# A change to a kernel

A Trainium2 kernel in raw Bass. Each change is traced through the code before it is run; then its result is given, and at the end why.

## The inputs

From the reference program:

~~~python
D_MODEL = 1024
BATCH = 1
SEQ = 256
DEPTH = 2
HY_WIDTH = 768
HY_EMB = 33
HY_FFN = 64
HY_FAST_DECAY_PCT = 0.3
HY_SLOW_DECAY_PCT = 1.5
HY_TARGET = 1e-2
HEAD_DIM = 64
ATT_GROUPS = ((128, 1), (512, 4), (2048, 16))
HEADS_PER_GROUP = 4
N_HEADS = HEADS_PER_GROUP * len(ATT_GROUPS)
ATT_WIDTH = N_HEADS * HEAD_DIM
ATT_OUT = HEADS_PER_GROUP * HEAD_DIM
ROPE_THETA = 10000.0
N_BRANCHES = 2
IN_SPLITS = (3 * HY_WIDTH, ATT_WIDTH, ATT_WIDTH, ATT_WIDTH, D_MODEL, D_MODEL)
IN_COLS = sum(IN_SPLITS)
N_EXPERTS = 16
N_GROUPS = 4
EXPERTS_PER_GROUP = N_EXPERTS // N_GROUPS
TOP_K = 2
D_EXPERT = 512
NORM_EPS = 1e-6
MASK_VALUE = -1e30
kernel_name = "hybrid_hyena_dilated_attn_grouped_moe_encoder"
_drawn_inputs = setup_inputs
def setup_inputs(seed: int = 0) -> dict:
    key = jax.random.key(seed)
    ks = iter(jax.random.split(key, 32))
    def nrm(shape, scale):
        return jax.random.normal(next(ks), shape, jnp.float32) * scale
    D, E, F = D_MODEL, N_EXPERTS, D_EXPERT
    C3 = 3 * HY_WIDTH
    return {
        "x": nrm((BATCH, SEQ, D), 1.0),
        "c": nrm((BATCH, D), 1.0),
        "norm1_g": 1.0 + nrm((DEPTH, D), 0.02),
        "norm2_g": 1.0 + nrm((DEPTH, D), 0.02),
        "w_ada": nrm((DEPTH, D, 6 * D), D ** -0.5),
        "b_ada": nrm((DEPTH, 6 * D), 0.02),
        "w_in": nrm((DEPTH, D, IN_COLS), D ** -0.5),
        "w_sc": nrm((DEPTH, 3, C3), 3 ** -0.5),
        "b_sc": nrm((DEPTH, C3), 0.02),
        "hf_w1": nrm((DEPTH, HY_EMB, HY_FFN), HY_EMB ** -0.5),
        "hf_b1": nrm((DEPTH, HY_FFN), 0.1),
        "hf_w2": nrm((DEPTH, HY_FFN, HY_FFN), HY_FFN ** -0.5),
        "hf_b2": nrm((DEPTH, HY_FFN), 0.1),
        "hf_w3": nrm((DEPTH, HY_FFN, HY_FFN), HY_FFN ** -0.5),
        "hf_b3": nrm((DEPTH, HY_FFN), 0.1),
        "hf_w4": nrm((DEPTH, HY_FFN, 2 * HY_WIDTH), 0.01),
        "hf_freq": 1.0 + nrm((DEPTH, HY_FFN), 0.01),
        "hy_bias": nrm((DEPTH, HY_WIDTH), 0.5),
        "w_br_h": nrm((DEPTH, HY_WIDTH, D), HY_WIDTH ** -0.5),
        "w_br_a": nrm((DEPTH, ATT_OUT, D), ATT_OUT ** -0.5),
        "w_out": nrm((DEPTH, D, D), D ** -0.5),
        "router_w": nrm((D, E), D ** -0.5),
        "router_bias": nrm((E,), 0.01),
        "moe_w1": nrm((DEPTH, E, D, F), D ** -0.5),
        "moe_w3": nrm((DEPTH, E, D, F), D ** -0.5),
        "moe_w2": nrm((DEPTH, E, F, D), F ** -0.5),
        "final_g": 1.0 + nrm((D,), 0.02),
    }
def setup_inputs(seed=0):
    import zlib
    import numpy as np
    out = dict(_drawn_inputs(seed))
    spreads = {}
    factors = {'hf_freq': 8.0, 'final_g': 2.796}
    for name, (base, spread) in spreads.items():
        noise = np.random.default_rng([zlib.crc32(name.encode()), seed]).standard_normal(out[name].shape)
        drawn = base * np.exp(spread * noise) if base else spread * noise
        out[name] = __import__('jax').numpy.asarray(drawn.astype(out[name].dtype))
    for name, factor in factors.items():
        out[name] = (out[name] * factor).astype(out[name].dtype)
    return out
~~~

## The kernel

This version passes the check below. Parts that the changes do not touch are left out, as marked.

~~~python
from collections import deque
from contextlib import ExitStack
import numpy as np
import concourse.bass as bass
from concourse import mybir
F32 = mybir.dt.float32
I32 = mybir.dt.int32
ALU = mybir.AluOpType
ACT = mybir.ActivationFunctionType
AX = mybir.AxisListType
P = 128
D = 1024
# ... lines 13 to 15 left out
ND = D // P
# ... lines 17 to 21 left out
HD = 64
# ... lines 23 to 51 left out
W = 512
# ... lines 53 to 167 left out
def trunk_kernel(nc, t, out):
    with ExitStack() as ctx:
# ... lines 170 to 188 left out
        g1b = wide[:, 2 * 8 * W - D:2 * 8 * W]
# ... lines 190 to 268 left out
        mT = xn[:, :, :].rearrange("p t d -> p (t d)").rearrange("p (k n) -> p k n", k=ND)
        mtmp = region(W)
# ... lines 271 to 309 left out
        fing = g1b
        def hw4(l, b, n):
            rows = slice(l * FFN, (l + 1) * FFN)
# ... lines 313 to 317 left out
        bank = [ctx.enter_context(nc.psum_tensor(f"bank{i}", [P, 512], F32)) for i in range(8)]
# ... lines 319 to 356 left out
        v_chain = sem("v_chain")
# ... lines 358 to 409 left out
        p_wo = sem("p_wo")
        v_wo = sem("v_wo")
# ... lines 412 to 437 left out
        a_actT = sem("a_actT")
        p_selT = sem("p_selT")
        a_selT = sem("a_selT")
        p_down = sem("p_down")
        p_half = sem("p_half")
        v_yS = sem("v_yS")
        p_sc = sem("p_sc")
        v_acc = sem("v_acc")
        def spill_sems(tag):
            return {n: sem(f"{n}_{tag}") for n in (
                "x_in", "x_sel", "x_hg", "x_ahg", "x_vhg", "x_up", "x_sil", "x_act", "x_turn", "x_aturn",
                "x_down", "x_yS", "x_sc", "x_acc")}
        spill = [spill_sems(L) for L in range(DEPTH)]
        def head(L):
            yield from (("ada", b) for b in range(N_EARLY) if L == 0)
            for b in range(8):
                yield "in", b
                if N_EARLY + b < N_LATE:
                    yield "ada", N_EARLY + b
            yield from (("in", 8), ("in", IN_A), ("ada", N_LATE), ("ada", N_LATE + 1), ("in", IN_A + 1))
            for b in range(2):
                if L + 1 < DEPTH:
                    yield "next", b
                yield "brh", b
            for b in range(2):
                if L + 1 < DEPTH:
                    yield "next", 2 + b
                yield "in", IN_A + 2 + b
            yield from (("bra", 0), ("out", 0), ("out", 1))
        loads = []
        for L in range(DEPTH):
            loads += [(L,) + key + (None,) for key in head(L)]
            loads += [(L, "moe", (s, m, e), h) for s in range(STEPS) for m in range(3) for h in range(2)
                      for e in range(max(TILES[s]) + 1)]
        plan = {}
        def place_blocks():
            landings = [0] * len(halves)
            free = [(u, None) for u in range(EXTRA)]
            for key in loads:
                L, kind, b, half = key
                if kind == "moe":
                    if (b, half) == ((0, 0, 0), 0):
                        free = [(u, None) for u in (TABLE, EXTRA, EXTRA + 1, EXTRA + 2)]\
                            + [f for f in free if f[0] < EXTRA] + [(EXTRA + 3, None)]
                        if L + 1 == DEPTH:
                            free.insert(12, (ROWS, None))
                    if (b, half) == ((0, 1, 0), 0):
                        free.append((TAIL, None))
                    u, old = free.pop(0)
                    while (L, u) in LAST and b[0] > LAST[L, u]:
                        u, old = free.pop(0)
                    plan[key] = halves[u], u, landings[u] + 16, [old]
                    free.append((u, key))
                else:
                    at = {u: i for i, (u, _) in enumerate(free)}
                    r = min((r for r in range(RING) if 2 * r in at and 2 * r + 1 in at),
                            key=lambda r: max(at[2 * r], at[2 * r + 1]))
                    olds = [free[at[2 * r + h]][1] for h in range(2)]
                    free = [f for f in free if f[0] // 2 != r]
                    u = 2 * r
                    plan[key] = ring[r], u, landings[u] + 16, olds[:1] if olds[0] == olds[1] else olds
                    free += [(u, key), (u + 1, key)]
                landings[u] += 16
        place_blocks()
        def slot(L, kind, b, half=None):
            space, u, value, _ = plan[L, kind, b, half]
            return space, slot_in[u], value
        def released(L, kind, b, half):
            if kind == "ada":
                return (p_ada, b + 1) if L == 0 and b < N_EARLY else (v_ada, L * N_ADA + b + 1)
            if kind == "next":
                return v_ada, (L + 1) * N_ADA + b + 1
            if kind == "in":
                if b < 4:
                    return p_u, L * NSC + 4 * b + 4
                if b < 7:
                    return p_qk, L * 6 + 2 * b - 7
                return (p_v, L * 3 + (1, 3)[b - 7]) if b < IN_A else (p_gate, L * 8 + 2 * (b - IN_A) + 2)
            if kind == "brh":
                return p_br, L * 8 + 2 * b + 2
# ... lines 518 to 524 stand in the diff
            return (p_up, (L * STEPS + s) * 2 + 1 + m) if m < 2 else (p_down, (L * STEPS + s + 1) * 2)
        def acc(L, n):
            if N_EARLY <= n < N_LATE:
                return acc_main[n % 2]
            return (acc_next if L or n >= N_LATE else acc_start)[n % 2]
        def rate_bank(l, n):
            return filter_bank(l, n) if l else bank[1 + n]
        def spectra_after(L, c):
            u = 2 * (c - FILTER_C)
            return range(u, u + 2) if L == 0 and c >= FILTER_C and u < 8 else ()
        def taps_after(L, c):
            return range(4 + 2 * c, 6 + 2 * c) if L == 0 and c < 2 else ()
        def nyquist_after(L, c):
            return L == 0 and c == FILTER_C + 4
        def taps_in(L, s, spot):
            return range(4 * spot, 4 * spot + 4) if L + 1 < DEPTH and s == TAPS_STEP else ()
        def spectra_in(L, s, spot):
            return range(4 * spot, 4 * spot + 4) if L + 1 < DEPTH and s == SPECTRA_STEP else ()
        def nyquist_in(L, s):
            return L + 1 < DEPTH and s == SPECTRA_STEP + 1
        def filter_bank(L, n):
            return bank[(5, 4 if L else 7)[n]]
        s_settled = sem("s_settled")
        v_ss = sem("v_ss")
        v_rs = sem("v_rs")
        a_xn1 = sem("a_xn1")
        def settle(eng):
            eng.sem_inc(s_settled, 1)
        block = ctx.enter_context(nc.Block())
        @block.sync
        def _(sp):
            sp.dma_start(zpos[0:EMB, :], t["zpos"]).then_inc(s_mlp, 16)
            sp.dma_start(hw1[:, :, :], t["hf_w1"].rearrange("l k n -> k l n")).then_inc(s_mlp, 16)
            for n, name in ((0, "hf_b1"), (3, "hf_freq")):
                sp.dma_start(hrow[n:n + 1, :], t[name].rearrange("(a l) n -> a (l n)", a=1)).then_inc(s_mlp, 16)
            for n in range(2):
                sp.dma_start(rates[32 * n:32 * n + 1, :], t["decay"][n:n + 1, :]).then_inc(s_rates, 16)
            for L, kind, b, half in loads:
                _, u, _, olds = plan[L, kind, b, half]
                dst, landing, _ = slot(L, kind, b, half)
                for old in olds:
                    if old:
                        done, value = released(*old)
                        sp.wait_ge(done, value)
                    elif u == TABLE:
                        sp.wait_ge(p_br, L * 8 + 1)
                    elif u == ROWS:
                        sp.wait_ge(p_br, L * 8 + 8)
                    elif u == TAIL:
                        sp.wait_ge(v_sel, L * STEPS + 2)
                    elif u == EXTRA + 3:
                        sp.wait_ge(v_wo, (L + 1) * 4)
                    elif u >= EXTRA:
                        sp.wait_ge(p_br, L * 8 + 4)
                if kind == "bra":
                    sp.dma_start(dst[:, 0:2 * D].rearrange("p (k f) -> p k f", f=D),
                                 t["w_br_a"][L, :, :].rearrange("(k p) f -> p k f", p=P)).then_inc(landing, 16)
                elif kind == "brh":
                    sp.dma_start(dst[:, 0:NH_CH * W].rearrange("p (k f) -> p k f", f=W),
                                 t["w_br_h"][L, :, b * W:(b + 1) * W].rearrange("(k p) f -> p k f", p=P))\
                      .then_inc(landing, 16)
                elif kind == "moe":
                    s, m, e = b
                    if (m, e, half) == (0, 0, 0) and s >= len(FIXED):
                        if s == len(FIXED):
                            sp.wait_ge(v_order, L + 1)
                            sp.sem_inc(s_settled, 1)
                        experts = [sp.value_load(order_i[0:1, r:r + 1], min_val=0, max_val=NE - 1)
                                   for r in RANKS[s]]
                    elif s < len(FIXED):
                        experts = FIXED[s]
                    name, order = ("moe_w1", "moe_w3", "moe_w2")[m], "(p k) f -> p k f"
                    part = slice(half * (NF if m == 2 else ND) // 2, (half + 1) * (NF if m == 2 else ND) // 2)
                    sp.dma_start(dst.rearrange("p (k f) -> p k f", f=D if m == 2 else FE),
                                 t[name][L, experts[e], :, :].rearrange(order, p=P)[:, part, :]).then_inc(landing, 16)
                else:
                    l = L + (kind == "next")
                    src = {"ada": t["w_ada"], "next": t["w_ada"], "in": t["w_in"], "out": t["w_out"]}[kind]
                    sp.dma_start(dst[:, :].rearrange("p (k f) -> p k f", f=W),
                                 src[l, :, b * W:(b + 1) * W].rearrange("(k p) f -> p k f", p=P)).then_inc(landing, 16)
# ... lines 605 to 610 left out
        def _(pool):
# ... lines 612 to 625 left out
            for L in range(DEPTH):
# ... lines 627 to 637 left out
                for n, g in ((2, g1b), (5, g2b)):
# ... lines 639 to 642 left out
                for j in range(4):
                    half = slice(64 * (j % 2), 64 * (j % 2) + 64)
# ... lines 645 to 660 left out
        def _(pe):
            def mm(dst, lhsT, rhs, start, stop):
                return pe.matmul(dst, lhsT, rhs, start=start, stop=stop, skip_group_check=True)
# ... lines 664 to 666 left out
            def keep_clock_short(b, n):
                for _ in range(n):
                    mm(bank[b][:, 0:P], ident, ident, True, True)
            for L in range(DEPTH):
# ... lines 671 to 741 left out
                if L == 0:
# ... lines 743 to 751 left out
                    for s, w in ((1, hw2), (2, hw3)):
                        pe.wait_ge(a_fh, s)
                        settle(pe)
                        for l in range(DEPTH):
                            rows = slice(l * FFN, (l + 1) * FFN)
# ... lines 757 to 765 left out
                    keep_clock_short(3, 7)
# ... lines 767 to 783 left out
                    keep_clock_short(7, 3)
                    ada_post(3)
                    keep_clock(7, 2)
                    keep_clock_short(7, 2)
                else:
                    keep_clock(6, 12)
                    keep_clock_short(6, 2)
# ... lines 791 to 840 left out
                def conv_back(c):
# ... lines 842 to 845 left out
                    part = slice(c * P, (c + 1) * P)
# ... lines 847 to 889 left out
                def scores(tt):
                    if tt:
                        pe.wait_ge(v_s, L * NT + tt)
                    for xx in range(2):
                        for hh in range(HPG):
                            rows = slice(hh * HALF, (hh + 1) * HALF)
                            mm(bank[hh][:, 0:SEQ], qr[rows, 0, xx, tt * P:(tt + 1) * P], kr[rows, 0, xx, :],
                               xx == 0, xx == 1)
                    for c in range(2):
                        part = slice((2 * tt + c) * CLASS, (2 * tt + c + 1) * CLASS)
                        for g in (1, 2):
                            for xx in range(2):
                                for hh in range(HPG):
                                    rows = slice(hh * HALF, (hh + 1) * HALF)
# ... lines 904 to 914 left out
                def values(u):
                    tt, hh = u // HPG, u % HPG
                    pe.wait_ge(a_pt, L * UNITS + u + 1)
                    rows, cols = slice(hh % 2 * HD, hh % 2 * HD + HD), slice(hh * HD, (hh + 1) * HD)
                    o = hh // 2 * SEQ + tt * P
                    for kt in range(NT):
                        mm(bank[6][rows, o:o + P], v0[:, kt, cols], pT[:, kt * P:(kt + 1) * P], kt == 0, False)
                    for c in range(2):
                        last = mm(bank[6][rows, o + c * CLASS:o + (c + 1) * CLASS], v12[:, 2 * tt + c, cols],
# ... lines 924 to 927 left out
                    if q >= 1 and half == 0:
                        pe.wait_ge(a_gate, L * 8 + 2 * q + tt - 1)
                    for k in range(4 * half, 4 * half + 4):
                        last = mm(bank[(7, 4)[tt]][:, :], hT[:, k, tt * P:(tt + 1) * P], w[:, k, :],
                                  k == 0, k == ND - 1)
                    if half:
                        last.then_inc(p_gate, 1)
                pe.wait_ge(v_sh, 2 * L + 1)
                near_values()
                pe.wait_ge(v_qk, (L + 1) * 6)
                scores(0)
                class_values(0)
                scores(1)
                class_values(1)
                pe.wait_ge(a_v, (L + 1) * 3)
                for u in range(UNITS):
                    turn_prob(u)
                    gate(u // 4, u // 2 % 2, u % 2)
                    values(u)
                    if u in (2, 4):
                        ada_post(N_LATE + (u - 2) // 2)
                    if u == 5:
                        pe.wait_ge(v_sh, 2 * L + 2)
                        pe.wait_ge(v_mod, (L + 1) * 4)
                        mm(bank[1][:, 0:NE], ones, shift_sum, True, True).then_inc(p_sh, 1)
                if L + 1 < DEPTH:
                    ada_post(0, L + 1)
                def branch(q, w, src, ks, o):
                    for tt in range(NT):
                        if q >= 1:
                            pe.wait_ge(v_br, L * 8 + 2 * q + tt - 1)
                        for k in range(ks):
                            last = mm(bank[2 + tt][:, :], src[:, k, tt * P:(tt + 1) * P], w[:, k, o:o + W],
                                      k == 0, k == ks - 1)
                        last.then_inc(p_br, 1)
                for q in range(2):
                    wv = landed("brh", q)[:, 0:NH_CH * W].rearrange("p (k f) -> p k f", f=W)
                    branch(q, wv, x0T, NH_CH, 0)
                    if L + 1 < DEPTH:
                        ada_post(1 + q, L + 1)
                for q in (2, 3):
                    for tt in range(NT):
                        gate(q, tt, 0)
                        gate(q, tt, 1)
                        if L + 1 < DEPTH and (q, tt) == (2, 1):
                            ada_post(3, L + 1)
                wv = landed("bra", 0)[:, 0:2 * D].rearrange("p (k f) -> p k f", f=D)
                pe.wait_ge(a_yat, L + 1)
                branch(2, wv, yatT, 2, 0)
                branch(3, wv, yatT, 2, W)
                for k in range(ND):
                    if k % 4 == 0:
                        pe.wait_ge(v_br, L * 8 + 6 + k // 2)
                    for tt in range(NT):
                        last = pe.transpose(bank[(5, 6, 7, 4)[k // 2]][:, (k % 2) * SEQ + tt * P:(k % 2) * SEQ + (tt + 1) * P],
                                            merged[:, tt, k * P:(k + 1) * P], ident)
                    if k % 2:
                        last.then_inc(p_mt, 1)
                if L + 1 < DEPTH:
                    pe.wait_ge(v_A1, L + 2)
                def turn_x(tt):
                    pe.wait_ge(v_wo, L * 4 + NT + tt + 1)
                    columns = x[:, tt, :].rearrange("p (m k) -> p k m", k=ND)
                    for k in range(ND):
                        last = pe.transpose(bank[4 + 2 * tt + k // 4][:, (k % 4) * P:(k % 4 + 1) * P],
                                            columns[:, k, :], ident)
                        if k % 4 == 3:
                            last.then_inc(p_tr, 1)
                def route(tt):
                    for r in range(2):
                        if r == 0:
                            pe.wait_ge(v_ra, L + 1)
                            pe.wait_ge(v_xT, L * NT + tt + 1)
                        else:
                            pe.wait_ge(a_xT, L * NT + tt + 1)
                        for j in range(4):
                            k = 4 * r + j
                            last = mm(bank[tt][32 * j:32 * j + 32, 0:P], routerA[:, k, :], xT[:, tt, k, :],
                                      r == 0, r == 1)
                    last.then_inc(p_part, 1)
# ... lines 1008 to 1025 stand in the diff
                    last = mm(bank[2][:, tt * NE:(tt + 1) * NE], part[:, tt, :], fold, True, True)
                last.then_inc(p_lg, 1)
                keep_clock(3, 9)
                keep_clock_short(3, 3)
                pe.wait_ge(v_oh, L + 1)
                mm(bank[5][:, 0:2 * NE], tri, rt[oh], True, False)
                mm(bank[5][:, NE:2 * NE], ones, rb[oh][:, 0, :], False, True).then_inc(p_pos, 1)
                mm(bank[6][:, 0:NE], ones, rb[oh][:, 0, :], True, False)
                mm(bank[6][:, 0:NE], ones, rb[oh][:, 1, :], False, True).then_inc(p_pos, 1)
                def gather(s):
                    pe.wait_ge(v_sel, L * STEPS + s + 1)
                    if s >= 2:
                        pe.wait_ge(v_acc, (L * STEPS + s - 2) * 4 + 2)
                    for k in range(ND):
                        for tt in range(NT):
                            last = mm(bank[2 + k // 4][:, (k % 4) * P:(k % 4 + 1) * P], xn[:, tt, k * P:(k + 1) * P],
                                      sel[:, tt, :], tt == 0, tt == NT - 1)
                        if k % 4 == 3:
                            last.then_inc(p_hg, 1)
                def up(s, which):
                    n = L * STEPS + s
                    for k in range(ND):
                        if k % (ND // 2) == 0:
                            ws = []
                            for e in range(max(TILES[s]) + 1):
                                w, landing, value = slot(L, "moe", (s, which, e), k // (ND // 2))
                                pe.wait_ge(landing, value)
                                ws.append(w.rearrange("p (k f) -> p k f", f=FE))
                        if which == 0 and k == 0:
                            pe.wait_ge(a_hg, n + 1)
                        if which == 0 and k == 4:
                            pe.wait_ge(v_hg, n + 1)
                        for j in range(4):
                            last = mm(bank[which][32 * j:32 * j + 32, :], hg[:, k, 32 * j:32 * j + 32],
                                      ws[TILES[s][j]][:, k % (ND // 2), :], k == 0, k == ND - 1)
                        if k == ND // 2 - 1:
                            last.then_inc(p_half, 1)
                    last.then_inc(p_up, 1)
                def turn(s):
                    n = L * STEPS + s
                    pe.wait_ge(v_act, n + 1)
                    for f in range(NF):
                        last = pe.transpose(bank[0][:, f * P:(f + 1) * P], act[:, f::NF], ident)
                    last.then_inc(p_actT, 1)
                    for tt in range(NT):
                        last = pe.transpose(bank[1][:, tt * P:(tt + 1) * P], selg[s % 2][:, tt, :], ident)
                    last.then_inc(p_selT, 1)
                def down(s):
                    n = L * STEPS + s
                    pe.wait_ge(a_actT, n + 1)
                    for part in range(2):
                        ws = []
                        for e in range(max(TILES[s]) + 1):
                            w, landing, value = slot(L, "moe", (s, 2, e), part)
                            pe.wait_ge(landing, value)
                            ws.append(w.rearrange("p (k f) -> p k f", f=D))
                        for h in range(2):
                            for f in range(part * NF // 2, (part + 1) * NF // 2):
                                for j in range(4):
                                    last = mm(bank[6 + h][32 * j:32 * j + 32, :], actT[:, f, 32 * j:32 * j + 32],
                                              ws[TILES[s][j]][:, f % (NF // 2), h * W:(h + 1) * W],
                                              f == 0, f == NF - 1)
                            if part:
                                last.then_inc(p_down, 1)
                        if part == 0:
                            last.then_inc(p_half, 1)
                def scatter(s):
                    n = L * STEPS + s
                    pe.wait_ge(a_selT, n + 1)
                    k = 0
                    for tt in range(NT):
                        for h in range(2):
                            if tt == 0:
                                pe.wait_ge(v_yS, n * 2 + h + 1)
                            if n:
                                pe.wait_ge(v_acc, (n - 1) * 4 + k + 1)
                            if L + 1 < DEPTH and k == 2 and s + 1 == TAPS_STEP - 1:
                                pe.wait_ge(a_dec, (L + 2) * 8)
                            if L + 1 < DEPTH and k == 2 and s + 1 in (TAPS_STEP, TAPS_STEP + 1):
                                pe.wait_ge(v_kt, (L + 1) * 12 + 4 * (s + 2 - TAPS_STEP))
# ... lines 1106 to 1120 left out
                keep_clock_short(7, 2)
# ... lines 1122 to 1187 left out
        def _(sc):
# ... lines 1189 to 1197 left out
            for L in range(DEPTH):
# ... lines 1199 to 1283 left out
                for j in range(4):
                    sc.wait_ge(p_mt, L * 4 + j + 1)
                    sc.activation(mT[:, 2 * j:2 * j + 2, :].rearrange("p k n -> p (k n)"), bank[(5, 6, 7, 4)[j]][:, :], ACT.Copy)\
                      .then_inc(a_mt, 1)
                def square_part(n, tt):
                    sc.wait_ge(v_wo, L * 4 + 2 * n + tt + 1)
# ... lines 1290 to 1400 left out
        def _(dv):
# ... lines 1402 to 1411 left out
            def link(ins):
                count[0] += 1
                ins.then_inc(v_chain, 1)
                dv.wait_ge(v_chain, count[0])
            for L in range(DEPTH):
# ... lines 1417 to 1438 left out
                def ada_gate(n):
                    if n // 2 in (2, 5):
                        g = g1b if n // 2 == 2 else g2b
                        cols = slice((n % 2) * W, (n % 2 + 1) * W)
                        dv.wait_ge(s_gbias, L * 96 + 32)
                        dv.wait_ge(p_mod, L * N_ADA + n + 1)
                        dv.tensor_tensor(g[:, cols], bank[7 if n < N_LATE else 1][:, :], g[:, cols], ALU.add).then_inc(v_mod, 1)
# ... lines 1446 to 1474 left out
                def shift_and_scale(l):
                    dv.wait_ge(p_mod, l * N_ADA + N_EARLY)
                    cols = slice(0, 2 * ND)
                    link(dv.tensor_tensor(modT[:, cols], bank[0 if l else 6][:, cols], bT[:, l, cols], ALU.add))
# ... lines 1479 to 1564 left out
                def second_shift_and_scale():
                    dv.wait_ge(s_gbias, L * 96 + 96)
                    cols = slice(3 * ND, 5 * ND)
                    link(dv.tensor_tensor(modT[:, cols], modT[:, cols], b2[:, L, :, :].rearrange("p a k -> p (a k)"),
# ... lines 1569 to 1594 left out
                def conv_product(u):
# ... lines 1596 to 1601 left out
                    cols = slice(n * HW2, (n + 1) * HW2)
                    zr, zs = bank[2 * (u % 2)][:, 0:HW2], bank[2 * (u % 2) + 1][:, 0:HW2]
                    kx = KX[:, cols] if m == 0 else Kr[:, 1, cols]
                    dv.tensor_tensor(ct[0], zr, Kr[:, m, cols], ALU.mult)
                    dv.tensor_tensor(ct[1], zs, Ks[:, m, cols], ALU.mult)
                    dv.tensor_tensor(ct[2], zr, Ks[:, m, cols], ALU.mult)
                    link(dv.tensor_tensor(ct[3], zs, kx, ALU.mult))
                    dv.tensor_tensor(Kr[:, m, cols], ct[0], ct[1], ALU.subtract)
                    dv.tensor_tensor(Ks[:, m, cols], ct[2], ct[3], ALU.add).then_inc(v_z, 1)
                def conv_out(c):
                    dv.wait_ge(p_y, L * NH_CH + c + 1)
                    even, odd = bank[c % 4][:, 0:FOLD], bank[c % 4][:, FOLD:2 * FOLD]
                    near, far, hyb = zvT[:, c, 0:P], zvT[:, c, P:SEQ], vT[:, R_HYB + c:R_HYB + c + 1]
                    dv.scalar_tensor_tensor(near, near, hyb, even[:, 1:FOLD], ALU.mult, ALU.add)
                    link(dv.scalar_tensor_tensor(far, far, hyb, even[:, P - 1::-1], ALU.mult, ALU.add))
                    dv.tensor_tensor(near, near, odd[:, 1:FOLD], ALU.add)
                    link(dv.tensor_tensor(far, far, odd[:, P - 1::-1], ALU.subtract))
                    dv.tensor_tensor(x0T[:, c, :], x0T[:, c, :], zvT[:, c, :], ALU.mult).then_inc(v_y, 1)
                def softmax(tt):
                    part = slice(tt * HPG, (tt + 1) * HPG)
                    for hh in range(HPG):
                        u = tt * HPG + hh
                        dv.wait_ge(p_s, L * UNITS + u + 1)
                        settle(dv)
                        last = dv.tensor_tensor_reduce(out=prob[:, u, :], in0=bank[hh][:, 0:KEYS], in1=mask[:, tt, :],
                                                       scale=1.0, scalar=-3e38, op0=ALU.add, op1=ALU.max,
                                                       accum_out=stat[:, 0, u:u + 1])
                    link(last)
                    dv.tensor_scalar(stat[:, 2, part], stat[:, 0, part], -SCALE, None, ALU.mult).then_inc(v_s, 1)
                    dv.wait_ge(a_p, L * NT + tt + 1)
                    link(dv.tensor_scalar(stat[:, 1, part], stat[:, 1, part], 1e-30, None, ALU.max))
                    link(dv.reciprocal(stat[:, 3, part], stat[:, 1, part]))
                    for u in range(tt * HPG, (tt + 1) * HPG):
                        dv.tensor_scalar(prob[:, u, :], prob[:, u, :], stat[:, 3, u:u + 1], None, ALU.mult)\
                          .then_inc(v_p, 1)
                dv.wait_ge(v_u, (L + 1) * NSC)
                dv.wait_ge(s_rest, 16 * (N_REST + L))
                rope(0)
                ada_parts(8, 0, 4)
                rope(1)
                conv_product(0)
                conv_product(1)
                ada_parts(8, 4, 8)
                rope(2)
                conv_product(2)
                conv_product(3)
                ada_parts(8, 8, 12)
                rope(3)
                for c in range(4):
                    conv_out(c)
                ada_parts(8, 12, 16)
                rope(4)
                for c in range(4, NH_CH):
                    conv_out(c)
                keep_rows()
                rope(5)
                for tt in range(NT):
                    softmax(tt)
                second_shift_and_scale()
                ada_parts(N_LATE, 0, 2 * ND)
                ada_gate(N_LATE)
                ada_gate(N_LATE + 1)
                def next_sums(first, stop):
                    for n in range(first, stop if L + 1 < DEPTH else first):
                        for k in range(ND):
                            ada_part(n, k, L + 1, "next")
                next_sums(0, 1)
                dv.wait_ge(p_sh, L + 1)
                link(dv.tensor_copy(shift_logit, bank[1][:, 0:NE]))
                next_sums(1, 2)
                for q in range(4):
                    if q == 1:
                        next_sums(2, 3)
                    if q == 2:
                        next_sums(3, N_EARLY)
                        if L + 1 < DEPTH:
                            shift_and_scale(L + 1)
                        link(dv.memset(routerA, 0.0))
                        dv.tensor_tensor(routerA[:, :, 0:NE], router[:, :, :],
                                         A2[:, :].unsqueeze(2).to_broadcast([P, ND, NE]), ALU.mult).then_inc(v_ra, 1)
                    for tt in range(NT):
                        dv.wait_ge(a_gate, L * 8 + 2 * q + tt + 1)
                        dv.wait_ge(p_br, L * 8 + 2 * q + tt + 1)
                        cols = slice((q % 2) * W, (q % 2 + 1) * W)
                        if q < 2:
                            dv.tensor_tensor(merged[:, tt, cols], bank[2 + tt][:, :], sg[:, q % 2, tt, :], ALU.mult)\
                              .then_inc(v_br, 1)
                        else:
# ... lines 1690 to 1697 stand in the diff
                    dv.wait_ge(v_wo, L * 4 + 2 * n + tt + 1)
                def keep_xT(tt):
                    dv.wait_ge(p_tr, L * 8 + 4 + 2 * tt + 1)
                    dv.tensor_copy(xT[:, tt, 0:4, :].rearrange("p k s -> p (k s)"), bank[4 + 2 * tt][:, :])\
                      .then_inc(v_xT, 1)
                add_to_x(0, 0)
                add_to_x(0, 1)
                dv.wait_ge(a_chain, L * 4 + 2)
# ... lines 1706 to 1712 stand in the diff
                dv.tensor_tensor(ss[:, :], ssq[:, 1, :], sse[:, :], ALU.add)
                link(dv.reciprocal(rs[:, :], rs[:, :]))
                link(dv.scalar_tensor_tensor(ss[:, :], ss[:, :], -0.5, rs[:, :], ALU.mult, ALU.mult))
                link(dv.tensor_tensor(ss[:, :], ss[:, :], rs[:, :], ALU.mult))
                link(dv.scalar_tensor_tensor(rs[:, :], ss[:, :], 1.5, rs[:, :], ALU.add, ALU.mult))
                dv.wait_ge(p_lg, L + 1)
                for tt in range(NT):
                    last = dv.scalar_tensor_tensor(rb[logit][:, tt, :], bank[2][:, tt * NE:(tt + 1) * NE],
                                                   rs[:, tt:tt + 1], shift_logit, ALU.mult, ALU.add)
                last.then_inc(v_lg, 1)
                def per_group(r):
                    return r.rearrange("p (a e) -> p a e", e=EPG)
                groups4 = [P, NT * NG, EPG, EPG]
                among = [P, NT, NG, NG]
                dv.wait_ge(a_lg, L + 1)
                link(dv.tensor_tensor(rb[biased], rb[score], rbias[:, :].unsqueeze(1).to_broadcast([P, NT, NE]), ALU.add))
                b3 = per_group(rt[biased])
                link(dv.tensor_tensor(better[0], b3.unsqueeze(2).to_broadcast(groups4),
                                      b3.unsqueeze(3).to_broadcast(groups4), ALU.is_gt))
                link(dv.tensor_tensor(better[1], better[0], upper.unsqueeze(1).to_broadcast(groups4), ALU.mult))
                link(dv.tensor_tensor(better[2], better[1], better[1].rearrange("p a e f -> p a f e"), ALU.subtract))
                link(dv.tensor_reduce(per_group(rt[ahead]), better[2], AX.X, ALU.add))
                link(dv.tensor_tensor(per_group(rt[top]), per_group(rt[ahead]),
                                      two.unsqueeze(1).to_broadcast([P, NT * NG, EPG]), ALU.is_lt))
                link(dv.tensor_tensor(rt[tA], rt[top], rt[biased], ALU.mult))
                link(dv.tensor_reduce(gscore.rearrange("p t g -> p (t g)"), per_group(rt[tA]), AX.X, ALU.add))
                link(dv.tensor_tensor(ahead_g[0], gscore.unsqueeze(2).to_broadcast(among),
                                      gscore.unsqueeze(3).to_broadcast(among), ALU.is_gt))
                link(dv.tensor_tensor(ahead_g[1], ahead_g[0], upper.unsqueeze(1).to_broadcast(among), ALU.mult))
                link(dv.tensor_tensor(ahead_g[2], ahead_g[1], ahead_g[1].rearrange("p t g h -> p t h g"), ALU.subtract))
                link(dv.tensor_reduce(grank, ahead_g[2], AX.X, ALU.add))
                link(dv.tensor_tensor(chosen, grank, once.unsqueeze(1).to_broadcast([P, NT, NG]), ALU.is_lt))
                chosen4 = chosen.rearrange("p t g -> p (t g)").unsqueeze(2).to_broadcast([P, NT * NG, EPG])
                dv.tensor_tensor(per_group(rt[oh]), per_group(rt[top]), chosen4, ALU.mult).then_inc(v_oh, 1)
                dv.wait_ge(v_oh, L + 1)
                mx = stat[:, 7, 0:NT]
                link(dv.tensor_tensor(rt[gate_], rt[oh], rt[score], ALU.mult))
                link(dv.tensor_reduce(mx, rb[gate_], AX.X, ALU.add))
                link(dv.reciprocal(mx, mx))
                link(dv.tensor_tensor(rb[gate_], rb[gate_], mx.unsqueeze(2).to_broadcast([P, NT, NE]), ALU.mult))
                dv.wait_ge(p_pos, L * 2 + 1)
                link(dv.scalar_tensor_tensor(rt[pos_], bank[5][:, 0:NT * NE], 1.0, rt[oh], ALU.add, ALU.mult))
                def first_two(r):
                    return rb[r][:, :, FIRST[0]:FIRST[1] + 1:FIRST[1] - FIRST[0]].unsqueeze(3)\
                        .to_broadcast([P, NT, 2, CAP_FIRST])
                def halves(a):
                    return a.rearrange("p t (j s) -> p t j s", j=2)
                counted = iota[:, 1:CAP_FIRST + 1].unsqueeze(1).unsqueeze(1).to_broadcast([P, NT, 2, CAP_FIRST])
                dv.tensor_tensor(halves(sel), counted, first_two(pos_), ALU.is_equal).then_inc(v_sel, 1)
                dv.wait_ge(v_sel, L * STEPS + 1)
                link(dv.tensor_tensor(halves(selg[0]), halves(sel), first_two(gate_), ALU.mult))
                def select(s):
                    b = s % 2
                    for tt in range(NT):
                        dv.tensor_scalar(selg[b][:, tt, :], iota, where[:, s, tt:tt + 1], token[:, 2, tt:tt + 1],
                                         ALU.is_equal, ALU.mult)
                        last = dv.tensor_scalar(selh[:, tt, :], iota, where[:, s, NT + tt:NT + tt + 1],
                                                token[:, 3, tt:tt + 1], ALU.is_equal, ALU.mult)
                    link(last)
                    link(dv.tensor_tensor(selg[b], selg[b], selh, ALU.add))
                    dv.tensor_scalar(sel, selg[b], 0.0, None, ALU.is_gt).then_inc(v_sel, 1)
                def rows_to_h():
                    for k in range(4, ND):
                        last = dv.tensor_scalar(hg[:, k, :], bank[3][:, (k - 4) * P:(k - 3) * P], A2[:, k:k + 1],
                                                modT[:, 3 * ND + k:3 * ND + k + 1], ALU.mult, ALU.add)
                    return last
                def accumulate(s):
                    n = L * STEPS + s
                    k = 0
                    for tt in range(NT):
                        for h in range(2):
                            cols = slice(h * W, (h + 1) * W)
                            dv.wait_ge(p_sc, n * 4 + k + 1)
                            if n:
                                dv.wait_ge(v_acc, (n - 1) * 4 + k + 1)
                            k += 1
                            dv.tensor_tensor(x[:, tt, cols], x[:, tt, cols], bank[2 + 2 * tt + h][:, :], ALU.add)\
                              .then_inc(v_acc, 1)
                dv.wait_ge(p_hg, L * STEPS * 2 + 2)
                rows_to_h().then_inc(v_hg, 1)
# ... lines 1793 to 1836 left out
                for s in range(STEPS):
# ... lines 1838 to 1859 left out
                    for h in range(2):
                        cols = slice(h * W, (h + 1) * W)
                        dv.wait_ge(p_down, n * 2 + h + 1)
                        dv.tensor_tensor(yS[:, cols], bank[6 + h][:, :], g2b[:, cols], ALU.mult).then_inc(v_yS, 1)
                accumulate(STEPS - 1)
                dv.wait_ge(v_acc, (L + 1) * STEPS * 4)
                with dv.If(over > 0):
# ... lines 1867 to 1870 left out
                    with dv.Fori(0, NE) as e:
                        for b in range(TURNS):
# ... lines 1873 to 1891 left out
                            for h in range(2):
                                cols = slice(h * W, (h + 1) * W)
                                last = dv.tensor_tensor(yS[:, cols], bank[6 + h][:, :], g2b[:, cols], ALU.mult)
                            last.then_inc(X["x_yS"], 1)
                            dv.wait_ge(X["x_sc"], i + 1)
                            for tt in range(NT):
                                for h in range(2):
                                    cols = slice(h * W, (h + 1) * W)
                                    last = dv.tensor_tensor(x[:, tt, cols], x[:, tt, cols],
# ... lines 1901 to 1915 left out
            for tt, h in ((0, 1), (1, 0), (1, 1)):
                cols = slice(h * W, (h + 1) * W)
                dv.scalar_tensor_tensor(xn[:, tt, cols], x[:, tt, cols], rs[:, tt:tt + 1], fing[:, cols],
# ... lines 1919 to 1938 left out
~~~

## The check

Each version is built for the chip and then run in the instruction-level simulator with its race detector on. The run must end, and the outputs must be finite and agree with the reference within bounds. A version can fail by a data race, a semaphore race, a deadlock, NaN or inf, wrong values, a read of memory that it has not written, or a refusal by the build. The simulator fills memory that was never written with NaN and refuses most reads of bytes that still belong to an earlier tile. The race detector takes semaphore waits and drains, with what follows from them, as order. Queue order serves between TensorE's matmuls and transposes, except in the row-tile case below; on another engine it does not order a compute instruction's write after an earlier compute instruction's read, whatever the distance. It also counts as data races, when nothing orders them, two engines on one PSUM bank and 32-partition quadrant, reads included; two matmuls from different row tiles of one tiling mode into one bank and quadrant; and two Pool instructions in which different Q7 cores both read or both write the same 16 partitions, the cores being counted from each operand's start partition. A wait on an engine's compute instruction covers its earlier compute instructions. Most reads of SBUF or PSUM bytes last written under another tensor's name are refused, padding included.

## Change 1, to the kernel above

~~~diff
--- before.py
+++ after.py
@@ -518,7 +518,7 @@
             if kind == "bra":
                 return p_br, L * 8 + 8
             if kind == "out":
-                return p_wo, L * 4 + 2 * b + 2
+                return p_wo, L * 5 + (2, 5)[b]
             s, m, _ = b
             if half == 0:
                 return p_half, (L * STEPS + s) * 3 + m + 1
@@ -1008,18 +1008,25 @@
                 for n in range(2):
                     w = block_of("out", n)
                     for tt in range(NT):
+                        if n == 1 and tt == 1:
+                            break
                         for k in range(ND):
                             if n == 0 and tt == 0 and k % 2 == 0:
                                 pe.wait_ge(a_mt, L * 4 + k // 2 + 1)
-                            if n == 1 and tt == 1 and k == ND // 2:
-                                turn_x(0)
                             last = mm(bank[2 * n + tt][:, :], mT[:, k, tt * P:(tt + 1) * P], w[:, k, :],
                                       k == 0, k == ND - 1)
                         last.then_inc(p_wo, 1)
+                for c in range(2):
+                    if c:
+                        turn_x(0)
+                    cols = slice(c * W // 2, (c + 1) * W // 2)
+                    for k in range(ND):
+                        last = mm(bank[(3, 1)[c]][:, cols], mT[:, k, P:2 * P], w[:, k, cols], k == 0, k == ND - 1)
+                    last.then_inc(p_wo, 1)
                 route(0)
-                keep_clock_short(1, 4)
+                keep_clock_short(2, 4)
                 turn_x(1)
-                keep_clock_short(1, 2)
+                keep_clock_short(2, 2)
                 route(1)
                 for tt in range(NT):
                     pe.wait_ge(a_part, L * NT + tt + 1)
@@ -1690,8 +1697,14 @@
                             link(dv.tensor_tensor(mtmp, bank[2 + tt][:, :], sg[:, q % 2, tt, :], ALU.mult))
                             dv.tensor_tensor(merged[:, tt, cols], merged[:, tt, cols], mtmp, ALU.add).then_inc(v_br, 1)
                             dv.wait_ge(v_br, L * 8 + 2 * q + tt + 1)
+                def add_last_to_x(c):
+                    cols = slice(W + c * W // 2, W + (c + 1) * W // 2)
+                    dv.wait_ge(p_wo, L * 5 + 4 + c)
+                    link(dv.tensor_tensor(mtmp[:, 0:W // 2], bank[(3, 1)[c]][:, c * W // 2:(c + 1) * W // 2], g1b[:, cols],
+                                          ALU.mult))
+                    return dv.tensor_tensor(x[:, 1, cols], x[:, 1, cols], mtmp[:, 0:W // 2], ALU.add)
                 def add_to_x(n, tt):
-                    dv.wait_ge(p_wo, L * 4 + 2 * n + tt + 1)
+                    dv.wait_ge(p_wo, L * 5 + 2 * n + tt + 1)
                     cols = slice(n * W, (n + 1) * W)
                     link(dv.tensor_tensor(mtmp, bank[2 * n + tt][:, :], g1b[:, cols], ALU.mult))
                     dv.tensor_tensor(x[:, tt, cols], x[:, tt, cols], mtmp, ALU.add).then_inc(v_wo, 1)
@@ -1706,7 +1719,9 @@
                 dv.tensor_scalar(sse[:, :], ssq[:, 0, :], EPS, None, ALU.add).then_inc(v_sse, 1)
                 add_to_x(1, 0)
                 keep_xT(0)
-                add_to_x(1, 1)
+                link(add_last_to_x(0))
+                add_last_to_x(1).then_inc(v_wo, 1)
+                dv.wait_ge(v_wo, L * 4 + 4)
                 keep_xT(1)
                 dv.wait_ge(v_sse, L + 1)
                 dv.wait_ge(a_sq, L * 2 + 2)
~~~

### Trace

1. Hunks in order.
 - `released("out", b)` changes from `L * 4 + 2 * b + 2` to `L * 5 + (2, 5)[b]` on `p_wo`.
 - The PE loop breaks at n=1, tt=1. A two-trip loop replaces that group, with 256 columns in `bank[3]` and 256 in `bank[1]`, and `turn_x(0)` between them.
 - The clock fillers move from bank 1 to bank 2.
 - The new `add_last_to_x(c)` reads `bank[(3, 1)[c]]`, `g1b`, `mtmp` and `x`. `add_to_x` waits on the `L * 5` base.
 - `add_to_x(1, 1)` becomes two halves, one `v_wo` increment and one wait.

2. Does `p_wo` still count consistently? In layer 0, n=0 gives 1 and 2. With n=1, tt=0 gives 3, and at tt=1 `break` leaves only the tt loop. The c loop gives 4 and 5. Layer 1 gives 6, 7, 8, 9 and 10.
 The DVE waits `L * 5 + 2 * n + tt + 1` are 1, 2 and 3 in layer 0, then 6, 7 and 8. `L * 5 + 4 + c` gives 4, 5, then 9, 10. All agree. No printed wait on `p_wo` keeps a factor of 4. The omitted Activation and Pool lines could hold one, but they are not shown.

3. Can a weight block be overwritten early? Block 0 of "out" is read by groups 1 and 2, and `(2, 5)[0]` is 2. Block 1 is read by the group of tt=0 and by both halves, and the last increment makes 5. In layer 1 the values are 7 and 10. PE completes matmuls in program order, so 5 covers all readers.

4. Do the halves compute the right product? `w` after the loop is `block_of("out", 1)`. Half 0 multiplies `mT[:, k, P:2 * P]` by `w[:, k, 0:256]` into bank 3 columns 0:256. Half 1 uses 256:512 into bank 1 columns 256:512.
 The DVE reads `bank[3][:, 0:256]` with `g1b` columns 512:768, and `bank[1][:, 256:512]` with 768:1024. It adds them to `x[:, 1, ...]` over the same columns. These are output columns W onwards, as in the former full-width operation. k=0 starts and k=7 stops each group, eight terms each.

5. Does the first matmul of half 1 collide with a reader of bank 1? Bank 1 held n=0, tt=1, read by `add_to_x(0, 1)`. Before half 1, `turn_x(0)` executes `pe.wait_ge(v_wo, L * 4 + NT + tt + 1)`, which is `L * 4 + 3`. That value comes from `add_to_x(1, 0)`, issued after `add_to_x(0, 1)`, whose own final wait had passed. The bank 1 read is therefore ordered ahead. Its data is already in `x`, so overwriting it costs nothing.

6. Bank 3 in half 0: its former contents came from `branch`, tt=1. The merge transposes wait `v_br` at `L * 8 + 6` and then `L * 8 + 8`, the last covering the final DVE read of bank 3. The write follows. During half 1, the DVE may read bank 3 while PE writes bank 1, and these are different banks.

7. Who else writes banks 1 and 3 while the DVE reads the halves? `route(0)` writes bank 0, the fillers bank 2, and `turn_x(1)` banks 6 and 7. `route(1)` writes `bank[1][32 * j:32 * j + 32, 0:P]`, the same bank and quadrants as columns 256:512, so order is required.
 `turn_x(1)` precedes it on PE and waits `v_wo >= L * 4 + 4`. That increment is on `add_last_to_x(1)`'s add, after the linked multiply that read bank 1. Bank 3 is next written by `keep_clock(3, 9)`, later still. The bits cleared by `route(1)` belong to a finished and consumed group.

8. Is bank 2 free for the fillers? It held n=1, tt=0, read by `add_to_x(1, 0)`, and `v_wo` at `L * 4 + 3` was awaited in `turn_x(0)`. The next use is `bank[2][:, tt * NE:(tt + 1) * NE]` by PE itself, with each matmul starting afresh, and the DVE reads it only after `p_lg`.
 Whether Activation's `square_part` sends its elementwise result to a PSUM bank stands in omitted lines. That point stays open. Fillers on bank 2 would matter only if it used that bank.

9. Does `mtmp` stay safe on the DVE, where queue order does not order a write after an earlier read? `add_to_x(1, 0)` ends with `dv.wait_ge(v_wo, L * 4 + 3)`, so its add is complete before the first half's multiply writes `mtmp[:, 0:256]`. That multiply is linked before its add. The add is wrapped by `link(add_last_to_x(0))`, so the second multiply starts after it. The second multiply is linked, its add increments `v_wo`, and `dv.wait_ge(v_wo, L * 4 + 4)` closes it.
 The multiplies take one PSUM and one SBUF input, and the adds take only SBUF. All are fp32 [128, 256], legal on VectorE.

10. Who reads `x[:, 1, ...]` during the halves? `turn_x(1)` waits for 4. `square_part(1, 1)` waits `v_wo, L * 4 + 2 * n + tt + 1`, also 4. Half 0's `x` write is covered because its link was awaited before the incrementing add. `turn_x(0)` reads only tile 0. SP's `EXTRA + 3` wait at `(L + 1) * 4` follows the last use of `mtmp` and the last reads of `mT`, since the DVE waited `p_wo` 5.

11. Is there a cycle? PE issues half 0, then waits `v_wo` 3, which needs only `p_wo` 3. The DVE waits in `keep_xT(0)` for `p_tr` at `L * 8 + 5`, given by `turn_x(0)`. It then waits `p_wo` 4, already posted, and 5, posted after half 1. Half 1 waits for nothing from `keep_xT`. `route(0)` waits `v_xT` at `L * NT + 1`, given by `keep_xT(0)` before the halves' waits. `turn_x(1)` waits 4, and the DVE has all it needs. No cycle closes.
 `turn_x(0)` writes banks 4 and 5, whose merge contents Activation copied under `a_mt`, awaited up to `L * 4 + 4` in the first group.

12. Weighing: every printed count, bank and buffer closes. The riskiest new access is half 1 into bank 1, between `add_to_x(0, 1)`'s read and `route(1)`'s write. `turn_x(0)`'s wait on `v_wo` closes the first side and `turn_x(1)`'s wait closes the second. What remains is an unseen `p_wo` wait with the old factor, or an unseen Activation use of bank 2, and either would show as a data race. The forecast is a pass.

Verdict before the run: it passes the check (chance of passing: 84 in 100).

### Result

The version passed the check. It also gave the right result on a Trainium2 chip.

## Why change 1 passed

A near version failed with a data race:

~~~text
PsumBankConflict: PSUM bank conflict (core 0): PE WRITE(bank3) and the earlier DVE READ(bank3) both use PSUM bank 3, partitions 0-31, and nothing orders them: the earlier instruction is DVE instruction #364 and engine PE is only synchronized with DVE instructions through #363.
Prior Instruction I-7461 : DVE TensorTensor wait:S[p_wo]>=4 out=[dt.float32@area_set+2048:[[6656, 128], [1, 256]]] in=[dt.float32@bank3_set:[[512, 128], [1, 256]], dt.float32@wide_set+7680:[[10241, 128], [1, 256]]] op=AluOpType.mult  update:S[v_chain]++1
[cut]
~~~

From that version to this one:

~~~diff
--- before.py
+++ after.py
@@ -1025,7 +1025,7 @@
                     last.then_inc(p_wo, 1)
                 route(0)
-                keep_clock_short(3, 4)
+                keep_clock_short(2, 4)
                 turn_x(1)
-                keep_clock_short(3, 2)
+                keep_clock_short(2, 2)
                 route(1)
                 for tt in range(NT):
~~~

The easiest place to break was bank 3. The new first half puts 256 columns there, and `add_last_to_x(0)` reads them only after `p_wo` reaches `L * 5 + 4`. At that point PE may already be in `route(0)` and the clock fillers, since neither waits for that read. `route(0)` waits `v_xT` from `keep_xT(0)`, which the DVE issues before the read.

The near version's fillers after `route(0)` wrote bank 3. Its message names that pair: a PE write to bank 3, and DVE TensorTensor `I-7461`, instruction #364, waiting `p_wo` >= 4. The operand `wide_set+7680` fits `g1b` columns from 512 (7168 + 512), so this is the first half's multiply in layer 0. PE was synchronized only through #363, likely the `keep_xT(0)` copy.

The line that keeps it right is `keep_clock_short(2, 4)`. Bank 2's reader, `add_to_x(1, 0)`, is covered by the `v_wo` wait of `L * 4 + 3` in `turn_x(0)`. `turn_x(1)` then waits `L * 4 + 4`, which covers the reads of banks 3 and 1 before `route(1)` writes bank 1 and `keep_clock(3, 9)` writes bank 3.

The rule, two engines on one bank and quadrant must be ordered, comes from the check and message; the PSUM page of the Trainium skill says the same of the chip.

The trace in hindsight. Steps 7 and 8 decided it: step 7 found that `turn_x(1)`'s wait for `v_wo` 4 covers the read of bank 1 and that bank 3 is next written later still, and step 8 that bank 2 is free through `v_wo` 3. Step 7 did not spell out that bank 3 fillers before `turn_x(1)` would race, which the near version shows. No step's conclusion is found false, but step 11's "needs only `p_wo` 3" leaves out `dv.wait_ge(a_chain, L * 4 + 2)`, which the DVE passes before `add_to_x(1, 0)`; the pass shows that this wait closes no cycle. Steps 2, 8 and 12 left open an unseen `p_wo` wait with the old factor and an unseen Activation use of bank 2; the pass shows that neither makes the check fail. Step 10's `EXTRA + 3` point rested partly on a region whose layout is left out. The separate chip run gave the right result.

To carry over. When a matmul group is split and its result moved to another PSUM bank, check every later PE write to that bank, clock fillers included, for a wait that covers the new reader. A wait for an instruction the reader's engine issued earlier does not cover it.
